# A change to a kernel

A Trainium2 kernel in Tile. Each change is traced through the code before it is run; then its result is given, and at the end why.

## The inputs

From the reference program:

~~~python
D_MODEL = 1024
BATCH = 1
SEQ = 512
DEPTH = 2
DEC_BATCH = 8
DEC_SEQ = 4
PAST_LEN = 256
PAGE_SIZE = 128
N_A_LAYERS = DEPTH // 2
N_B_LAYERS = DEPTH - N_A_LAYERS
D_FF = 2816
D_RNN = D_MODEL
N_RG_BLOCKS = 8
RG_BLOCK = D_RNN // N_RG_BLOCKS
CONV_W = 4
RG_C = 8.0
N_HEADS = 8
HEAD_DIM = D_MODEL // (2 * N_HEADS)
V_DIM = 2 * HEAD_DIM
Q_DIM = N_HEADS * 2 * HEAD_DIM
K_DIM = N_HEADS * 2 * HEAD_DIM
KV_DIM = K_DIM + N_HEADS * V_DIM
PLE_DIM = 256
ROPE_THETA = 10000.0
Q_BLOCK = 128
EPS = 1e-6
kernel_name = "hawk_yoco_diff_attention_step"
~~~

The reference program's inputs, by name, type and shape:

~~~text
x_prompt: float32 [1, 512, 1024]
x_sample: float32 [8, 4, 1024]
p_prompt: float32 [2, 1, 512, 256]
p_sample: float32 [2, 8, 4, 256]
cache_k: float32 [20, 128, 16, 64]
cache_v: float32 [20, 128, 8, 128]
page_table: int32 [8, 2]
state_conv: float32 [1, 8, 3, 1024]
state_rglru: float32 [1, 8, 1024]
ffn1_norm: float32 [2, 1024]
ffn1_w_gu: float32 [2, 1024, 5632]
ffn1_w_down: float32 [2, 2816, 1024]
mix_norm: float32 [2, 1024]
rg_w_in: float32 [1, 1024, 2048]
rg_conv_w: float32 [1, 4, 1024]
rg_conv_b: float32 [1, 1024]
rg_w_a: float32 [1, 8, 128, 128]
rg_b_a: float32 [1, 1024]
rg_w_i: float32 [1, 8, 128, 128]
rg_b_i: float32 [1, 1024]
rg_lambda: float32 [1, 1024]
rg_w_out: float32 [1, 1024, 1024]
kv_norm: float32 [1024]
w_kv: float32 [1024, 2048]
attn_w_q: float32 [1, 1024, 1024]
lambda_q1: float32 [1, 64]
lambda_k1: float32 [1, 64]
lambda_q2: float32 [1, 64]
lambda_k2: float32 [1, 64]
attn_subln: float32 [1, 128]
attn_w_o: float32 [1, 1024, 1024]
ffn2_norm: float32 [2, 1024]
ffn2_w_gu: float32 [2, 1024, 5632]
ffn2_w_down: float32 [2, 2816, 1024]
ple_norm: float32 [2, 1024]
ple_w_gate: float32 [2, 1024, 1024]
ple_w_proj: float32 [2, 256, 1024]
final_norm: float32 [1024]
~~~

## The kernel

This version passes the check below. Parts that the changes do not touch are left out, as marked.

~~~python
import math
from contextlib import ExitStack
import concourse.bass as bass
import concourse.tile as tile
from concourse import mybir
from concourse._compat import with_exitstack
F32 = mybir.dt.float32
F32R = mybir.dt.float32r
I32 = mybir.dt.int32
AF = mybir.ActivationFunctionType
OP = mybir.AluOpType
AX = mybir.AxisListType
PSUM = bass.MemoryType.PSUM
DRAM = bass.MemoryType.DRAM
P = 128
D = 1024
KC = D // P
SEQ = 512
DB = 8
DS = 4
NS = DB * DS
T = SEQ + NS
TA = 256
TB = T - TA
TH = T // 2
# ... lines 26 to 29 left out
NPG = 2
# ... lines 31 to 38 left out
VEC = {}
def _vec_layout():
    at = 0
# ... lines 42 to 53 left out
    at = 0
# ... lines 55 to 60 left out
def trunk_kernel(ctx: ExitStack, tc: tile.TileContext, I, O):
    nc = tc.nc
    pe, dve, act, pool, sp = nc.tensor, nc.vector, nc.scalar, nc.gpsimd, nc.sync
    cp = ctx.enter_context(tc.tile_pool(name="cp", bufs=1))
    wp = ctx.enter_context(tc.tile_pool(name="wp", bufs=3))
    npool = ctx.enter_context(tc.tile_pool(name="np", bufs=2))
    dram = ctx.enter_context(tc.tile_pool(name="dr", bufs=1, space=DRAM))
    psbox = [None]
    def open_pool(name, **kw):
        cm = tc.tile_pool(name=name, reuse_waits="tile", **kw)
        return cm.__enter__(), lambda: cm.__exit__(None, None, None)
    vec = cp.tile([P, NVEC], F32, name="vec")
    x = cp.tile([P, KC, T], F32, name="x")
    class Halves:
# ... lines 75 to 77 left out
        def part(self, q, dtype=F32R):
# ... lines 79 to 83 left out
    ones = cp.tile([P, P], F32, name="ones")
    onesr = cp.tile([P, P], F32R, name="onesr")
# ... lines 86 to 95 left out
    def v(name, k=0):
        at, _ = VEC[name]
        return vec[:, at + k : at + k + 1]
    def vs(name):
        at, n = VEC[name]
        return vec[:, at : at + n]
    def cst(name):
        at, n = CST[name]
# ... lines 104 to 106 left out
    vscr = dram.tile([2, 4, P, D], F32R, name="vscr")
    xscr = dram.tile([P, KC, T], F32, name="xscr")
    vnscr = dram.tile([NS, D], F32, name="vnscr")
    steps = []
    units, keeps, raw, ready = [], [], {}, {}
    def add_unit(unit, keep=None):
        units.append(unit)
        keeps.append(keep)
        return len(units) - 1
    def add(unit, fn, hold=0, keep=None):
        if unit is not None:
            add_unit(unit, keep)
        steps.append((unit, fn, hold, keep))
    waiting = []
    def later(fn, delay=1):
        waiting.append([delay, fn])
    def flush():
        for w in waiting[:]:
            w[0] -= 1
            if w[0] <= 0:
                waiting.remove(w)
                w[1]()
    at = {"dma": 0, "split": 0, "done": 0}
    slow = set()
    done_by = {}
    def load_unit():
        u = units[at["dma"]]
        if isinstance(u, dict):
            u["load"]()
            at["dma"] += 1
# ... lines 137 to 139 left out
        sp.dma_start(t[:, :cols], u.rearrange("p k n -> p (k n)"))
        raw[at["dma"]] = t, cols
        at["dma"] += 1
    def split_unit():
        u = units[at["split"]]
        if isinstance(u, dict):
            ready[at["split"]] = u["split"]()
            at["split"] += 1
            return
        t, cols = raw.pop(at["split"])
        if keeps[at["split"]]:
            h, lo = keeps[at["split"]](cols)
        else:
            h = wp.tile([P, 1024], F32R, tag="wh", name="wh")
            lo = wp.tile([P, 1024], F32R, tag="wl", name="wl")
        done_by[at["split"]] = (split_adding if at["split"] in slow else split)(h[:, :cols], lo[:, :cols], t[:, :cols])
        ready[at["split"]] = h, lo
        at["split"] += 1
    def new_ps(name="ps"):
        return psbox[0].tile([P, 1024], F32, tag="ps", name=name)
    HALF = ((P0, 512, 0, TA), (512, 512 + TB, TA, T))
    def mm3(ps, wh, wl, ks, ah, al, first=True, last=True, halves=HALF):
        n = len(ks)
        for q, (wc, k) in enumerate(ks):
            for s, (w, a) in enumerate(((wh, ah), (wh, al), (wl, ah))):
                for p0, p1, t0, t1 in halves:
                    pe.matmul(
                        ps[:, p0:p1], w[:, wc * P : (wc + 1) * P], a[:, k, t0:t1],
                        start=first and q == 0 and s == 0, stop=last and q == n - 1 and s == 2,
                    )
    def body(ps):
        return ps[:, P0 : P0 + T]
    def split(hi, lo, src, eng=dve):
        first = act.copy(hi, src)
        eng.tensor_tensor(lo, src, hi.bitcast(F32), op=OP.subtract)
        return first
    def split_adding(hi, lo, src):
        first = act.copy(hi, src)
        act.activation(lo, hi.bitcast(F32), AF.Copy, scale=-1.0)
        pool.dma_start(lo.bitcast(F32), src, accum_op=OP.add)
        return first
    def split_gain(hi, lo, src, g):
        act.activation(hi, src, AF.Copy, scale=g)
        dve.scalar_tensor_tensor(lo, src, g, hi.bitcast(F32), op0=OP.mult, op1=OP.subtract)
    def cdma(out, in_, eng=sp):
        eng.dma_start(out.bitcast(F32), in_.bitcast(F32))
    def rsqrt_small(y, var):
        yi = y.bitcast(I32)
        n, nb = var.shape
        t = npool.tile([P, 17], F32, tag="rs_t", name="rs_t")[:n, :nb]
        h = npool.tile([P, 17], F32, tag="rs_h", name="rs_h")[:n, :nb]
        hi = h.bitcast(I32)
        dve.tensor_scalar(hi, var.bitcast(I32), 1, None, op0=OP.logical_shift_right)
        dve.tensor_scalar(yi, hi, -1, 0x5F3759DF, op0=OP.mult, op1=OP.add)
        dve.tensor_scalar(h, var, -0.5, None, op0=OP.mult)
        for _ in range(3):
            dve.tensor_tensor(t, y, y, op=OP.mult)
            dve.tensor_tensor(t, t, h, op=OP.mult)
            dve.scalar_tensor_tensor(y, t, 1.5, y, op0=OP.add, op1=OP.mult)
    norm = {}
    def rsqrt_rows(out, ss, n, count, tr=None):
        nb = n // 32
# ... lines 202 to 208 stand in the diff
        dve.tensor_scalar(var, blocks[:, :, 0], 1.0 / count, EPS, op0=OP.mult, op1=OP.add)
        rsqrt_small(y, var)
        dve.tensor_copy(blocks, y[:, :, None].to_broadcast([np_, nb, 32]))
        return dve.transpose(out, tr)
    def square_in(m, eng=None):
        if m == 0:
            norm["acc"] = npool.tile([P, T], F32, tag="acc", name="acc", bufs=1)
            act.activation(norm["acc"], x[:, 0, :], AF.Square)
        else:
            sq = npool.tile([P, T], F32, tag="sq", name="sq", bufs=1)
# ... lines 219 to 237 stand in the diff
        split_gain(hi[:, m, :], lo[:, m, :], x[:, m, :], v(gain, m))
        square_in(m)
    F = {}
    def operands_begin():
        F["op"], F["closeo"] = open_pool("ffno", bufs=1)
        F["e"] = [F["op"].tile([P, KC // 2, 3, TH], F32R, name=f"e{s}") for s in "hl"]
    def weights_begin():
        F["w"], F["closew"] = open_pool("ffnw", bufs=2)
    def operand_main(m, gain):
        xm = x[:, m, :]
        if m < KC // 2:
            u = (F.get("w") or F["tmp"]).tile([P, T], F32, tag="t2", name="u", bufs=2 if F.get("w") else 1)
            act.copy(u[:, :TH], xm[:, :TH])
            dve.tensor_tensor(u[:, TH:], xm[:, :TH], xm[:, TH:], op=OP.subtract)
            xm = u
        split_gain(xgh[:, m, :], xgl[:, m, :], xm, v(gain, m))
    def operand_more(m, gain):
        k = m - KC // 2
        pp = F.get("w") or F["tmp"]
        bk = pp.tile([P, T], F32, tag="t1", name="bk")
        bm = pp.tile([P, T], F32, tag="t1", name="bm")
        e = pp.tile([P, 3, TH], F32, tag="cc", name="e", bufs=2 if F.get("w") else 1)
        act.activation(bk, x[:, k, :], AF.Copy, scale=v(gain, k))
        act.activation(bm, x[:, m, :], AF.Copy, scale=v(gain, m))
        dve.tensor_tensor(e[:, 0], bm[:, TH:], bk[:, TH:], op=OP.subtract)
        dve.scalar_tensor_tensor(e[:, 1], e[:, 0], -1.0, bk[:, :TH], op0=OP.mult, op1=OP.subtract)
        dve.scalar_tensor_tensor(e[:, 2], e[:, 1], -1.0, bm[:, :TH], op0=OP.mult, op1=OP.subtract)
        split(F["e"][0][:, k], F["e"][1][:, k], e)
    def operand(m, gain, pp=None):
        F["tmp"] = pp
# ... lines 268 to 270 left out
    def second(q, k):
        if q in (1, 5):
            return [t.parts[0][:, k, TH * (q == 5) : TH * (q == 5) + TH] for t in (xgh, xgl)]
        if q in (2, 3):
            return [t.parts[1][:, k, TH * (q == 3) : TH * (q == 3) + TH] for t in (xgh, xgl)]
        return [t[:, k, {7: 0, 6: 1, 4: 2}[q], :] for t in F["e"]]
    def product(ps, q, w, c0, ks=range(KC // 2), first=True):
        wh, wl = w
        for k in ks:
            bh, bl = second(q, k)
            for s, (a, b) in enumerate(((wh, bh), (wh, bl), (wl, bh))):
                pe.matmul(
                    ps, a[:, c0 + k * P : c0 + k * P + P], b,
                    start=first and k == 0 and s == 0, stop=k == KC // 2 - 1 and s == 2, skip_group_check=True,
                )
    def ffn(l, which, gain_out, spill_x=False, beside=None):
# ... lines 287 to 295 stand in the diff
            src = wgu[l, f]
            u = U[f]
            def load():
                u["x"] = wp.tile([P, 1024], F32, tag="raw", name="raw")
                sp.dma_start(u["x"], src[:, 2:4, :].rearrange("p k n -> p (k n)"))
            def take(t):
                u["x"] = t
            def cut():
                hi, lo = pair()
                late_low(hi, lo, u["x"])
                return hi, lo
            return {"load": load, "split": cut, "take": take, "src": src, "open": lambda: True}
        def unit_y(f):
# ... lines 309 to 319 stand in the diff
                late_low(hi, lo, u["r"][:, 0:2, :].rearrange("p k n -> p (k n)"))
                return hi, lo
            return {"load": load, "split": cut, "open": lambda: F.get("w") is not None}
        def unit_z(f):
            u = U[f]
            def cut():
                sum3(f)
# ... lines 327 to 333 stand in the diff
                u["s6"] = dve.tensor_tensor(u["r"][:, 1, :], u["r"][:, 0, :], u["x"][:, :512], op=OP.add)
        def sum3(f):
            u = U[f]
            if "s3" not in u:
                u["s3"] = dve.tensor_tensor(u["r"][:, 3, :], u["r"][:, 1, :], u["x"][:, 512:], op=OP.add)
# ... lines 339 to 345 stand in the diff
        def begin(f):
            u = U[f]
            u["ps"] = new_ps()
            u["b"], u["a_"] = u["ps"][:, :TH], u["ps"][:, 512 : 512 + TH]
            u["cc"] = F["w"].tile([P, 3, TH], F32, tag="cc", name="cc")
        def s0(f):
            u = U[f]
            begin(f)
            product(u["b"], 1, ready[u["ix"]], 0)
# ... lines 355 to 360 stand in the diff
            dve.tensor_tensor(t1[:, TH:], t1[:, TH:], norm["rb"][:, TH:], op=OP.mult)
# ... lines 362 to 368 stand in the diff
            u = U[f]
            product(u["a_"], 2, ready[u["ix"]], 512)
            up_first(f)
            finish()
        def up_first(f):
            u = U[f]
            u["t2"] = F["w"].tile([P, T], F32, tag="t2", name="t2")
            dve.tensor_tensor(u["t2"][:, :TH], u["a_"], u["cc"][:, 0], op=OP.add)
        def s4(f):
            u = U[f]
            product(u["b"], 4, u["w4"], 0, first=False)
            t1 = u["t1"]
            dve.tensor_tensor(t1[:, :TH], u["b"], norm["rb"][:, :TH], op=OP.mult)
            act.activation(t1, t1, AF.Silu, scale=-1.0)
            def hidden():
                t2, q = u["t2"], f - H["a"]
                dve.tensor_tensor(t2, t2, t1, op=OP.mult)
                act.copy(H["hh"][:, q, :], t2)
                later(lambda: dve.tensor_tensor(H["hl"][:, q, :], t2, H["hh"][:, q, :].bitcast(F32), op=OP.subtract), 3 if f < H["b"] - 1 else 1)
            later(hidden, 2 if f < H["b"] - 1 else 1)
        def s5(f):
            u = U[f]
            if f + 1 < H["b"]:
                sum6(f + 1)
            product(u["b"], 6, ready[u["iy"]], 512, first=False)
            act.copy(u["cc"][:, 1], u["b"])
            finish()
        def s6(f):
            u = U[f]
# ... lines 398 to 423 stand in the diff
        def down_done(m, part):
            ps = H.pop(("ps", m))
            t = F["w"].tile([P, T], F32, tag="t1", name="dn")
            dve.scalar_tensor_tensor(t, body(ps), 0.5, norm["rb"], op0=OP.mult, op1=OP.mult)
            dve.tensor_tensor(x[:, m, :], x[:, m, :], t, op=OP.add)
            if part == len(DOWN) - 1:
                x_ready(m, gain_out)
                if spill_x:
                    sp.dma_start(xscr[:, m, :], x[:, m, :])
                if m == KC - 1:
                    H["close"]()
                    F["closew"]()
                    F["closeo"]()
                    F["w"] = None
        def down(m, part):
            a, b = DOWN[part]
            def go(wh, wl):
                H["ps", m] = new_ps()
                w = wh, wl
                if m == 0:
                    H["w0"] = w
                    down_part(0, part, range(a, a + 4), w, True, False)
                    return
                if m == 1:
                    down_part(1, part, range(a, b - 1), w, True, False)
                    for q, y in ((0, H["w0"]), (1, w)):
                        down_part(q, part, [b - 1], y, False, True)
                        down_done(q, part)
                    return
                down_part(m, part, range(a, b), w, True, True)
                down_done(m, part)
                if beside and part == 0 and m == 4:
                    beside()
            return go
        def down_rest(part):
            a, b = DOWN[part]
# ... lines 460 to 471 stand in the diff
                u["ix"], u["iy"], u["iz"] = (add_unit(q(f)) for q in (unit_x, unit_y, unit_z))
# ... lines 473 to 495 stand in the diff
        def begin():
            yp, G["closey"] = open_pool("rgy", bufs=1, side="right")
            rp, G["close"] = open_pool("rg", bufs=2)
            G["pool"] = rp
            G["h"] = rp.tile([P, KC, T], F32, name="hs", bufs=1)
            G["yh"] = yp.tile([P, KC, T], F32R, name="yh")
            G["yl"] = yp.tile([P, KC, T], F32R, name="yl")
            G["sc"] = rp.tile([P, KC, DB, CW - 1], F32, name="sc", bufs=1)
            G["h0"] = rp.tile([P, KC, DB], F32, name="h0", bufs=1)
            G["nc"] = rp.tile([P, KC, DB + 1, CW - 1], F32, name="ncv", bufs=1)
            G["nh"] = rp.tile([P, KC, DB + 1], F32, name="nh", bufs=1)
            G["w"] = rp.tile([P, KC, 2, P], F32, name="wai", bufs=1)
            sp.dma_start(G["sc"], I["state_conv"])
            sp.dma_start(G["h0"], I["state_h"])
            sp.dma_start(G["w"], I["rg_ai"])
        def tmp(tag, bufs=1, cols=T):
# ... lines 512 to 514 left out
        def u_step(m):
            def go(wh, wl):
                if m == 0:
                    begin()
# ... lines 519 to 522 left out
                ps = new_ps()
                mm3(ps, wh, wl, [(k, k) for k in range(KC)], xgh, xgl)
                if m == 0:
                    norm_done()
                rb = norm["rb"]
                pb = body(ps)
                dve.tensor_tensor(ue[:, 3 : 3 + SEQ], pb[:, :SEQ], rb[:, :SEQ], op=OP.mult)
                dve.tensor_tensor(ues[:, :, 3:7], steps_of(pb), steps_of(rb), op=OP.mult)
# ... lines 531 to 543 left out
                later(rest)
            return go
        def rg_step(m):
            def go():
                cv = G.pop(("cv", m))
# ... lines 549 to 551 left out
                for q, (bias, s) in enumerate((("ba", r), ("bi", g))):
                    ps = new_ps()
                    for p0, p1, t0, t1 in HALF:
                        pe.matmul(ps[:, p0:p1], G["w"][:, m, q, :], cv[:, t0:t1], start=True, stop=True)
                    act.activation(s, body(ps), AF.Sigmoid, bias=v(bias, m))
                act.activation(t, r, AF.Tanh, scale=spc[:, m : m + 1])
                G["ch", m] = r, g, t
                later(lambda: dve.tensor_tensor(g, g, cv, op=OP.mult))
# ... lines 560 to 568 left out
                later(lambda: chain(m - 1))
                later(lambda: chain(m), 2)
            return go
        def chain(m):
            e, g, t = G.pop(("ch", m))
            s = G.pop(("s", m))
# ... lines 575 to 587 left out
            if m == KC - 1:
                sp.dma_start(O["conv"], G["nc"].rearrange("p k b s -> p (k b s)"))
                sp.dma_start(O["h"], G["nh"].rearrange("p k b -> p (k b)"))
        def gate_step(m):
            def go(wh, wl):
                ps = new_ps()
                mm3(ps, wh, wl, [(k, k) for k in range(KC)], xgh, xgl)
                g, z = tmp("gg", 2), tmp("gz")
                dve.tensor_tensor(g, body(ps), norm["rb"], op=OP.mult)
# ... lines 597 to 650 left out
    B = {}
    def ple_begin(l, final):
        B["pool"], B["close"] = open_pool(f"ple{l}", bufs=2)
        pp = B["pool"]
# ... lines 655 to 663 left out
    def ple_final(l):
        kept = {}
        def part(q):
            if q is None:
                return slice(P0, P0 + T), slice(0, T), T, HALF
            p0, p1, t0, t1 = HALF[q]
# ... lines 670 to 675 left out
        def gate(m, q):
            pr, tr, n, halves = part(q)
            def go(wh=None, wl=None):
# ... lines 679 to 684 left out
                if m == 0:
                    norm_done()
                    B["rb"] = norm["rb"]
                    B["acc"] = B["pool"].tile([P, T], F32, name="facc", bufs=1)
# ... lines 689 to 691 left out
                dve.tensor_tensor(z, ps[:, pr], B["rb"][:, tr], op=OP.mult)
                act.activation(z, z, AF.Sigmoid)
            return go
        def proj(m, q):
            pr, tr, n, halves = part(q)
            def go(wh=None, wl=None):
# ... lines 698 to 705 left out
                acc = B["acc"][:, tr]
                if m == 0:
                    act.activation(acc, xm, AF.Square)
                else:
                    sq = B["pool"].tile([P, T], F32, tag="fsq", name="fsq")[:, :n]
# ... lines 711 to 717 left out
        def store(q):
            pr, tr, n, _ = part(q)
            def go():
                ps = new_ps("ss")[:, :n]
                pe.matmul(ps, ones, B["acc"][:, tr], start=True, stop=False)
                pe.matmul(ps, ones, B["sq", q], start=False, stop=True)
                rb = B["pool"].tile([P, T], F32, tag="frb", name="frb")[:, :n]
# ... lines 725 to 742 left out
    def ple(l):
        def proj(m):
            def go(wh, wl):
                pp = new_ps()
                mm3(pp, wh, wl, [(0, 0), (1, 1)], B["ph"], B["pl"])
                z = B["z"]
                dve.tensor_tensor(z, z, body(pp), op=OP.mult)
                dve.tensor_tensor(x[:, m, :], x[:, m, :], z, op=OP.add)
                x_ready(m, "kv", B["kh"], B["kl"])
                if m == KC - 1:
                    B["close"]()
            return go
        def gate(m):
            def go(wh, wl):
                if m == 0:
                    ple_begin(l, False)
                ps = new_ps()
                mm3(ps, wh, wl, [(k, k) for k in range(KC)], xgh, xgl)
                if m == 0:
                    norm_done()
                    for k in range(2):
                        split(B["ph"][:, k, :], B["pl"][:, k, :], B["p"][:, k, :])
                z = B["z"] = B["pool"].tile([P, T], F32, tag="z", name="z")
                dve.tensor_tensor(z, body(ps), norm["rb"], op=OP.mult)
# ... lines 767 to 771 left out
    def rope_tables(pp, scale):
        cr = pp.tile([P, T], F32, name="cr", bufs=1)
        sr = pp.tile([P, T], F32, name="sr", bufs=1)
        sp.dma_start(cr, I["cos"])
        sp.dma_start(sr, I["sin"])
        for r in (cr, sr):
            if scale == 1.0:
                dve.tensor_tensor(r, r, norm["rb"], op=OP.mult)
            else:
                dve.scalar_tensor_tensor(r, r, scale, norm["rb"], op0=OP.mult, op1=OP.mult)
        return cr, sr
    def rope(pp, psa, psb, cr, sr):
        o1 = pp.tile([P, T], F32, tag="o1", name="o1")
        o2 = pp.tile([P, T], F32, tag="o2", name="o2")
        t = pp.tile([P, T], F32, tag="ot", name="ot", bufs=1)
        dve.tensor_tensor(o1, body(psa), cr, op=OP.mult)
        dve.tensor_tensor(t, body(psb), sr, op=OP.mult)
        dve.tensor_tensor(o1, o1, t, op=OP.subtract)
        dve.tensor_tensor(o2, body(psa), sr, op=OP.mult)
        dve.tensor_tensor(t, body(psb), cr, op=OP.mult)
        dve.tensor_tensor(o2, o2, t, op=OP.add)
        return o1, o2
    def spill(pp, scr, o, e):
        h = pp.tile([P, SEQ], F32R, tag="sph", name="sph", bufs=2)
        lo = pp.tile([P, SEQ], F32R, tag="spl", name="spl", bufs=2)
        split(h, lo, o[:, :SEQ])
        for s, t in ((0, h), (1, lo)):
            for hc in range(4):
                cdma(scr[s, e, :, hc, :], t[hc * 32 : (hc + 1) * 32, :])
    def shared_kv():
        def kstep(c):
            j, e = divmod(c, 2)
            def go(wh, wl):
                if c == 0:
                    operands_begin()
                    B["pool"], B["close"] = open_pool("rope", bufs=2)
                pp = B["pool"]
                ps = new_ps()
                mm3(ps, wh, wl, [(k, k) for k in range(KC)], B["kh"], B["kl"])
                operand(c, "ffn11", pp)
                if c == 1:
                    norm_done()
                    B["cr"], B["sr"] = rope_tables(pp, 1.0)
                if c == 4:
                    rt = B["rt"] = B["kv"].tile([P, 5], F32, name="rt", bufs=1)
                    pt = new_ps()
                    for q, (t0, t1) in enumerate(TC):
                        pe.transpose(pt[:, q * P : (q + 1) * P], norm["rb"][:, t0:t1], ident)
# ... lines 820 to 823 left out
                os = rope(pp, B["psa"], ps, B["cr"], B["sr"])
                for s, o in enumerate(os):
                    pool.tensor_copy(knew[:, 2 * j + s, :], o[:, SEQ:])
                    sp.dma_start(O["k"][2 * j + s], o)
                    spill(pp, kscr[j], o, s)
                if c == KC - 1:
                    B["close"]()
# ... lines 831 to 833 left out
        def vstep(nh, kk):
            def go(wh, wl):
                pp = B["kv"]
                if kk == 0:
                    B["vps"] = [new_ps() for _ in range(3)]
                banks = [B["vps"][c // 2][:, (c % 2) * 512 : (c % 2) * 512 + 512] for c in range(5)]
                for q in range(2):
                    k = 2 * kk + q
                    wv = slice(q * 512, (q + 1) * 512)
                    for c, (t0, t1) in enumerate(TC):
                        for s, (a, w) in enumerate(((B["kh"], wh), (B["kh"], wl), (B["kl"], wh))):
                            pe.matmul(banks[c], a[:, k, t0:t1], w[:, wv], start=k == 0 and s == 0, stop=k == KC - 1 and s == 2)
                if kk < 3:
# ... lines 847 to 853 stand in the diff
                        split(vh, vl, vo)
                        sp.dma_start(O["v"][c * P : (c + 1) * P, cols], vo)
                        cdma(vscr[0, c, :, cols], vh)
                        cdma(vscr[1, c, :, cols], vl)
                    else:
                        sp.dma_start(O["v"][SEQ:, cols], vo[P - NS :, :])
                        sp.dma_start(vnscr[:, cols], vo[P - NS :, :])
                if nh == 1:
                    B["closek"]()
            return go
        for c in range(KC):
            add(I["wk"][c], kstep(c))
# ... lines 866 to 868 left out
    def attention(gain_out):
# ... lines 870 to 883 left out
        def small(shape, tag, bufs=2):
            return A["x"].tile(shape, F32, tag=tag, name=tag, bufs=bufs)
        def gather(n, t=None):
            which, b = n // DB, ORDER[n % DB]
            for g in range(NPG):
                ins = pool.indirect_dma_start(
# ... lines 890 to 892 left out
                if t in A["paced"]:
                    tc.add_manual_dep(ins.ins, A["paced"][t].ins.name, SYNC, reason="pace of the gathers")
        ORDER = (0, 2, 4, 6, 1, 3, 5, 7)
        def load_head(h):
            j, h2 = divmod(h, 2)
            k = A["x"].tile([P, 2, 2, SEQ], F32R, tag="kst", name="kst", bufs=2)
            src = kscr[j].rearrange("s e d c t -> (e d) s c t")[:, :, 2 * h2 : 2 * h2 + 2, :]
            for r in (k[:64], k[64:]):
                cdma(r, src)
# ... lines 902 to 906 left out
        def begin():
            xp, A["closex"] = open_pool("attx", bufs=1)
            A["x"] = xp
            A["z"] = xp.tile([P, KC, 4, 48], F32, name="z")
            A["nmask"] = xp.tile([P, NS], F32, name="nmask")
            A["hm"] = xp.tile([P, 4], F32, name="hm")
            A["page"] = xp.tile([P, 2048], F32, name="page")
            A["a"], A["closea"] = open_pool("atta", bufs=2)
            ap_ = A["a"]
            tr = A["tri"] = ap_.tile([P, 2, 512], F32, tag="pr", name="trif")[:, 0, :384]
            A["mask"] = ap_.tile([P, 384], F32R, name="mask", bufs=1)
            A["idr"] = ap_.tile([P, P], F32R, name="idr", bufs=1)
            A["sel"] = ap_.tile([P, P], F32, name="sel", bufs=1)
            sp.dma_start(tr, cst("tri"))
            for n in ("nmask", "hm", "sel"):
                sp.dma_start(A[n], cst(n))
            A["dth"] = ap_.tile([P, 1664], F32R, name="dth", bufs=1)
            A["dtl"] = ap_.tile([P, 1664], F32R, name="dtl", bufs=1)
            for t in (A["dth"], A["dtl"]):
                pool.memset(t[:, 1408:1536].bitcast(F32), 0.0)
            A["q"], A["closeq"] = open_pool("attq", bufs=1)
            pool.memset(A["z"], 0.0)
            for n in range(3):
                gather(n)
        def mix_begin():
            for j in range(4):
                sp.dma_start(vn(j), vnscr[:, j * 256 : j * 256 + 256])
            load_head(1)
            load_values(0)
            A["od"] = [norm["acc"][:, :SEQ], norm["rb"][:, :SEQ]]
            act.copy(A["mask"], A["tri"])
            act.copy(A["idr"], ident)
            psbox[1]()
            A["ps"], A["closeps"] = open_pool("attps", bufs=1, space=PSUM)
            A["g"], A["closeg"] = open_pool("attg", bufs=1, space=PSUM)
        def qstep(c):
            j, e = divmod(c, 2)
            def go(wh, wl):
                if c == 0:
                    begin()
                qp = A["q"]
                if c < 3:
                    ps = new_ps()
                elif c == 3:
                    ps = A["ps"].tile([P, 2, 512], F32, tag="s", name="s", bufs=2).rearrange("p a b -> p (a b)")
# ... lines 952 to 961 left out
                if e == 0:
                    A["or"] = [qp.tile([P, T], F32R, tag=n, name=n, bufs=2) for n in ("o1", "o2")]
                    os = A["os"] = [o.bitcast(F32) for o in A["or"]]
                    def first():
# ... lines 966 to 968 left out
                else:
# ... lines 970 to 975 left out
                    def third(s):
# ... lines 977 to 979 left out
                        lo = ors[s][:, :SEQ]
# ... lines 981 to 1020 left out
            new = A["ps"].tile([P, 512], F32, tag="o", name="new")
# ... lines 1022 to 1031 left out
            sn = A["ps"].tile([P, 512], F32, tag="o", name="sn")
# ... lines 1033 to 1069 left out
        def combine():
            pt = A["g"].tile([P, 4 * NPG, P], F32, tag="w", name="cmb")
            nt = A["ps"].tile([P, 512], F32, tag="o", name="cmn")
# ... lines 1073 to 1082 left out
            for g in range(NPG):
                for par in range(2):
# ... lines 1085 to 1088 left out
                    src = t.rearrange("p (j g b r i) -> p j g b r i", j=4, g=NPG, r=2, i=8)[:, :, g, :, par, :]
# ... lines 1090 to 1126 left out
        def requests_out():
            ps = A["ps"].tile([P, 512], F32, tag="o", name="sdt")
            for j in range(4):
                pe.transpose(ps[:, j * P : j * P + P], A["sod"][:, j, :], ident)
            d, sq = A["sd"]
            src = ps.rearrange("p (j i) -> p j i", i=32)[:, :, :16]
            act.activation(sq.rearrange("p (j i) -> p j i", i=16), src, AF.Square)
            act.copy(d.rearrange("p (j i) -> p j i", i=16), src)
        def requests_norm():
            d, sq = A["sd"]
            ss = A["ps"].tile([P, 512], F32, tag="o", name="sss")
            pe.matmul(ss[:, :256], ones, sq, start=True, stop=True)
            tr = A["c"].tile([P, 256], F32, name="str")
# ... lines 1140 to 1143 left out
            for g in range(2):
                for q in range(2):
                    hi, lo = (t.parts[q][:, g::2, SEQ:].rearrange("p j (b q) -> p j b q", q=DS) for t in (xgh, xgl))
# ... lines 1147 to 1151 left out
            S = A["ps"].tile([P, 2, 512], F32, tag="s", name="s", bufs=2)
# ... lines 1153 to 1181 left out
        def s3(h, i):
            n = (i + 1) * P
            d = A.pop(("d", h, i))
            dt = A["ps"].tile([P, 512], F32, tag="dt", name="dt")
# ... lines 1186 to 1189 left out
            src = dt[:, :n].rearrange("p (k q) -> p k q", q=P)
            act.copy(blocks(A["dth"]), src)
            dve.tensor_tensor(blocks(A["dtl"]), src, blocks(A["dth"]).bitcast(F32), op=OP.subtract)
        def s4(h):
            vt = A.pop(("v", h))
            A.pop(("k", h))
            o = A["ps"].tile([P, 512], F32, tag="o", name="o")
# ... lines 1197 to 1203 left out
            sq = npool.tile([P, T], F32, tag="sq", name="osq", bufs=1)[:, :SEQ]
# ... lines 1205 to 1209 left out
        def head_sum(h):
            ss = A["ps"].tile([P, 512], F32, tag="o", name="ss")
# ... lines 1212 to 1214 left out
            if q == 0:
                A["tr"] = npool.tile([P, T], F32, tag="tr", name="tr", bufs=1)[:, :SEQ] if g < 2 else A["a"].tile([P, 512], F32, tag="dd", name="trl")
# ... lines 1217 to 1224 left out
            bc = A["ps"].tile([P, 512], F32, tag=("o", "dt", "dt")[GROUP[h][0]], name="bc")
# ... lines 1226 to 1247 left out
        t0 = 11
# ... lines 1249 to 1261 left out
        def tick(t):
            def go():
# ... lines 1264 to 1267 left out
                for fn, a in plan.get(t, ()):
                    if fn in (s4, load_head, load_values):
                        fn(*a)
                if rest:
                    rest()
                if 0 <= t - 2 < n:
                    s3(*todo[t - 2])
                if t >= t0:
# ... lines 1276 to 1278 left out
                for fn, a in plan.get(t, ()):
                    if fn not in (s4, load_head, load_values):
                        with ExitStack() as order:
                            if fn == head_out and a[0] == NH - 1 and 1:
                                order.enter_context(tc.issue_after(done_by[base + EARLY].ins))
                            fn(*a)
                if t < t0 and not 0:
# ... lines 1286 to 1292 left out
                    ps = A["ps"].tile([P, 2, 512], F32, tag="s", name="s", bufs=2).rearrange("p a b -> p (a b)")
# ... lines 1294 to 1296 left out
        def early_more():
            for m in range(EARLY):
                mm3(*A["w", m], [(k, k) for k in range(4, 7)], xgh, xgl, first=False, last=False)
        base = len(units) + KC
# ... lines 1301 to 1304 left out
        def early_done():
            for m in range(EARLY):
                mm3(*A["w", m], [(7, 7)], xgh, xgl, first=False)
# ... lines 1308 to 1313 left out
            psbox[0], psbox[1] = open_pool("ps", bufs=4, space=PSUM)
            operands_begin()
            weights_begin()
        def o_done(m, ps):
            dve.tensor_tensor(x[:, m, :], body(ps), x[:, m, :], op=OP.add)
            square_in(m)
# ... lines 1320 to 1324 left out
        def ostep(m):
            def go(wh, wl):
                ps = new_ps()
# ... lines 1328 to 1346 left out
    def start():
        psbox.append(None)
        psbox[0], psbox[1] = open_pool("ps", bufs=4, space=PSUM)
        act.dma_start(vec, I["vec"])
        operands_begin()
        weights_begin()
        first = [wp.tile([P, 1024], dt, tag=n, name=n) for n, dt in (("raw", F32), ("wh", F32R), ("wl", F32R))]
        half = [slice(0, 512), slice(512, 1024)]
        wx = units[0]["src"]
        def load_half(hf):
            sp.dma_start(first[0][:, half[hf]], wx[:, 2 + hf])
        def split_half(hf):
            raw0, h, lo = (t[:, half[hf]] for t in first)
            split(h, lo, raw0)
        for k in range(KC):
            sp.dma_start(x[:, k, :], I["x"][:, k, :])
            if k in (0, 4):
# ... lines 1364 to 1369 stand in the diff
        dve.memset(ones, 1.0)
        dve.tensor_copy(onesr, ones)
        act.activation(smallt, ones[:, 0:1], AF.Silu)
        warm = new_ps("warm")
        for _ in range(12):
            pe.matmul(warm[:, :P], ones, ones, start=True, stop=True)
        for k in range(KC):
            operand(k, "ffn10")
            if k in (0, 4):
# ... lines 1379 to 1386 stand in the diff
        tp, tclose = open_pool("tab", bufs=1)
        pt = tp.tile([P, DB * NPG], I32, name="pt", bufs=1)
        io = tp.tile([P, DB * NPG], I32, name="io", bufs=1)
        pool.dma_start(pt, I["page_table"].to_broadcast([P, DB * NPG]))
        pool.iota(io, pattern=[[0, DB * NPG]], base=0, channel_multiplier=1)
        dve.tensor_scalar(pt, pt, PAGE, None, op0=OP.mult)
        dve.tensor_tensor(idx, pt, io, op=OP.add)
        lv = tp.tile([P, 4, HD], F32, name="lv", bufs=1)
        pool.dma_start(lv, I["lams"].to_broadcast([P, 4 * HD]).rearrange("p (a d) -> p a d", a=4))
        n = KC + 2
        e = tp.tile([P, n], F32, name="e_in", bufs=1)
# ... lines 1398 to 1411 left out
        dve.tensor_scalar(fl, fl, magic, None, op0=OP.subtract)
# ... lines 1413 to 1439 left out
        dve.tensor_tensor(l1, g[:, KC + 1 : KC + 2], g[:, KC : KC + 1], op=OP.subtract)
        dve.tensor_scalar(l1, l1, LAM0, None, op0=OP.subtract)
# ... lines 1442 to 1444 left out
    def begin_tables():
        with tc.issue_after(norm["ins"].ins):
# ... lines 1447 to 1449 left out
    recurrent("ffn20")
    ffn(0, "ffn2", "ple0")
    ple(0)
    shared_kv()
    ffn(1, "ffn1", "mix1", spill_x=True)
    attention("ffn21")
    ffn(1, "ffn2", "ple1")
    ple_final(1)
    n = len(units)
    def may_load():
        if at["dma"] >= n:
# ... lines 1461 to 1467 stand in the diff
            while at["dma"] <= at["split"]:
                load_unit()
            split_unit()
        while may_load():
            load_unit()
    for u, fn, hold, _ in steps:
        if u is None and not hold:
            flush()
            fn()
            continue
        pump(hold)
        flush()
        if u is None:
            fn()
            continue
        fn(*ready.pop(at["done"]))
        at["done"] += 1
    psbox[1]()
def kernel(**inputs):
# ... lines 1487 to 1506 left out
    perm = np.arange(D).reshape(4, 4, 2, 32).transpose(0, 2, 1, 3).reshape(-1)
    A = {}
    A["x"] = tok(f["x_prompt"], f["x_sample"], D)
# ... lines 1510 to 1518 left out
    A["wk"] = tiled(f["w_kv"][:, :D][:, perm])
    A["wv"] = np.ascontiguousarray(f["w_kv"][:, D:].reshape(4, 2, P, 2, 512).transpose(3, 0, 2, 1, 4))
# ... lines 1521 to 1524 left out
    A["cache_k"] = np.ascontiguousarray(ck.transpose(0, 4, 6, 2, 3, 5, 1)).reshape(npool_ * PAGE, D)
    A["cache_v"] = np.ascontiguousarray(f["cache_v"].reshape(npool_ * PAGE, D))
# ... lines 1527 to 1544 left out
        at, n = CST[name]
# ... lines 1546 to 1551 left out
    rb, rc, rq = r // 16, (r // 4) % 2, r % 4
    kb, ks = np.arange(NS) // DS, np.arange(NS) % DS
    put("nmask", np.where((kb[None] == rb[:, None]) & (ks[None] <= rq[:, None]), 0.0, NEG))
# ... lines 1555 to 1559 left out
    put("sel", (r % 32 == 0)[:, None] * np.ones((1, P)))
    A["cst"] = cst
    outs = {
        "y": (P, KC, T), "k": (KC, P, T), "v": (T, D), "conv": (P, KC * (DB + 1) * (CW - 1)), "h": (P, KC * (DB + 1)),
    }
    nc = _bacc.Bacc("TRN2", target_bir_lowering=False, num_devices=1)
    ins = {n: nc.dram_tensor(f"in_{n}", a.shape, _mybir.dt.from_np(a.dtype), kind="ExternalInput").ap() for n, a in A.items()}
    res = {n: nc.dram_tensor(f"out_{n}", s, F32, kind="ExternalOutput").ap() for n, s in outs.items()}
    with _tile.TileContext(nc) as tc:
        trunk_kernel(tc, ins, res)
# ... lines 1570 to 1584 left out
~~~

## The check

Each version is built for the chip and then run in the instruction-level simulator with its race detector on. The run must end, and the outputs must be finite and agree with the reference within bounds. A version can fail by a data race, a semaphore race, a deadlock, NaN or inf, wrong values, a read of memory that it has not written, or a refusal by the build. The simulator fills memory that was never written with NaN and refuses most reads of bytes that still belong to an earlier tile. Tile gives a tile its slot at its first write; tiles of one tag take their slots in the order in which the code first writes them, while other ready work may be reordered; a deadlock over slots is found when the kernel is built.

## Change 1, to the kernel above

~~~diff
--- before.py
+++ after.py
@@ -202,7 +202,8 @@
         np_ = out.shape[0]
         if ss is not None:
             tr = npool.tile([P, T], F32, tag="tr", name="tr", bufs=1)[:, :n]
-            norm["read"] = dve.transpose(tr, ss)
+            for a, t0, t1 in ss if isinstance(ss, list) else [(ss, 0, n)]:
+                dve.transpose(tr[:, t0:t1], a)
         var = npool.tile([P, 17], F32, tag="rs_v", name="rs_v")[:np_, :nb]
         y = npool.tile([P, 17], F32, tag="rs_y", name="rs_y")[:np_, :nb]
         blocks = tr.rearrange("p (c j) -> p c j", j=32)
@@ -219,19 +220,27 @@
             act.activation(sq, x[:, m, :], AF.Square)
             (eng or (dve if m == KC - 1 else pool)).tensor_tensor(norm["acc"], norm["acc"], sq, op=OP.add)
         norm["old"] = True
-    def norm_done():
-        if not norm["old"]:
-            return
+    def norm_done(sums=None):
+        squares = norm.pop("squares", None)
+        if squares is None:
+            if not norm["old"]:
+                return
+            hi = npool.tile([P, T], F32R, tag="sq", name="acch", bufs=1)
+            lo = npool.tile([P, T], F32R, tag="tr", name="accl", bufs=1)
+            split(hi, lo, norm["acc"])
         norm["old"] = False
-        hi = npool.tile([P, T], F32R, tag="sq", name="acch", bufs=1)
-        lo = npool.tile([P, T], F32R, tag="tr", name="accl", bufs=1)
-        split(hi, lo, norm["acc"])
-        ps = new_ps("ss")
-        for s, a in enumerate((hi, lo)):
-            for p0, p1, t0, t1 in HALF:
-                pe.matmul(ps[:, p0:p1], onesr, a[:, t0:t1], start=s == 0, stop=s == 1)
+        if sums is None:
+            ps = new_ps("ss")
+            sums = [ps[:, p0:p1] for p0, p1, _, _ in HALF]
+        for out, (_, _, t0, t1) in zip(sums, HALF):
+            if squares is None:
+                for s, a in enumerate((hi, lo)):
+                    pe.matmul(out, onesr, a[:, t0:t1], start=s == 0, stop=s == 1)
+            else:
+                for k in range(KC):
+                    pe.matmul(out, ones, squares[:, k, t0:t1], start=k == 0, stop=k == KC - 1)
         rb = npool.tile([P, T], F32, tag="rb", name="rb", bufs=1)
-        norm["ins"] = rsqrt_rows(rb, body(ps), T, D)
+        norm["ins"] = rsqrt_rows(rb, [(out, t0, t1) for out, (_, _, t0, t1) in zip(sums, HALF)], T, D)
         norm["rb"] = rb
     def x_ready(m, gain, hi=None, lo=None):
         hi, lo = (xgh, xgl) if hi is None else (hi, lo)
@@ -287,9 +296,9 @@
         wgu, wdn = I[f"{which}_gu"], I[f"{which}_dn"]
         U = [{} for _ in range(FC)]
         H = {}
-        def late_low(hi, lo, src):
+        def late_low(hi, lo, src, delay=2):
             act.copy(hi, src)
-            later(lambda: dve.tensor_tensor(lo, src, hi.bitcast(F32), op=OP.subtract))
+            later(lambda: dve.tensor_tensor(lo, src, hi.bitcast(F32), op=OP.subtract), delay)
         def pair(cols=1024):
             return [wp.tile([P, 1024], F32R, tag=n, name=n)[:, :cols] for n in ("wh", "wl")]
         def unit_x(f):
@@ -309,11 +318,9 @@
             src = wgu[l, f]
             u = U[f]
             def load():
-                r = u["r"] = F["w"].tile([P, 4, 512], F32, tag="r", name="r")
+                r = u["r"] = F["w"].tile([P, 4, 512], F32, tag="r", name="r", bufs=3)
                 sp.dma_start(r[:, 0:4:2, :], src[:, 1:3, :])
                 pool.dma_start(r[:, 0:4:2, :], src[:, 0:2, :], accum_op=OP.add)
-                u["a"] = F["w"].tile([P, 512], F32, tag="a", name="a")
-                sp.dma_start(u["a"], src[:, 0, :])
             def cut():
                 sum6(f)
                 hi, lo = pair()
@@ -327,7 +334,10 @@
                 hi, lo = pair()
                 late_low(hi, lo, u["r"][:, 2:4, :].rearrange("p k n -> p (k n)"))
                 return hi, lo
-            return {"load": lambda: None, "split": cut, "open": lambda: True}
+            def load():
+                u["a"] = F["w"].tile([P, 512], F32, tag="a", name="a")
+                sp.dma_start(u["a"], wgu[l, f][:, 0, :])
+            return {"load": load, "split": cut, "open": lambda: True}
         def sum6(f):
             u = U[f]
             if "s6" not in u:
@@ -339,7 +349,7 @@
         def low4(f):
             u = U[f]
             u["w4"] = [F["w"].tile([P, 512], F32R, tag=n, name=n, bufs=1) for n in ("w4h", "w4l")]
-            late_low(*u["w4"], u["a"])
+            late_low(*u["w4"], u["a"], 1)
         def finish():
             ready.pop(at["done"])
             at["done"] += 1
@@ -355,6 +365,8 @@
             act.copy(u["cc"][:, 0], u["b"])
         def s1(f):
             u = U[f]
+            if f + 1 < H["b"]:
+                sum3(f + 1)
             product(u["b"], 7, ready[u["iz"]], 0, first=False)
             t1 = u["t1"] = F["w"].tile([P, T], F32, tag="t1", name="t1")
             dve.tensor_tensor(t1[:, TH:], u["b"], u["cc"][:, 2], op=OP.add)
@@ -362,7 +374,7 @@
             finish()
         def s2(f):
             u = U[f]
-            u["c"] = new_ps()[:, :TH]
+            u["c"] = (u["pc"] if "pc" in u else new_ps())[:, :TH]
             product(u["c"], 5, ready[u["iy"]], 0)
             act.copy(u["cc"][:, 2], u["c"])
         def s3(f):
@@ -398,26 +410,46 @@
             product(u["c"], 3, ready[u["iz"]], 512, first=False)
             dve.tensor_tensor(u["t2"][:, TH:], u["c"], u["cc"][:, 1], op=OP.add)
             low4(f)
-        def first_cycle(f):
-            u = U[f]
-            begin(f)
-            u["c"] = new_ps()[:, :TH]
+        def first_products():
+            u = U[0]
+            while waiting:
+                flush()
+            begin(0)
+            u["pc"] = new_ps()
+            u["c"] = u["pc"][:, :TH]
             for k in range(KC // 2):
                 product(u["b"], 1, ready[u["ix"]], 0, [k])
-                product(u["c"], 5, ready[u["iy"]], 0, [k])
+                if "squares" not in norm:
+                    product(u["c"], 5, ready[u["iy"]], 0, [k])
             act.copy(u["cc"][:, 0], u["b"])
-            act.copy(u["cc"][:, 2], u["c"])
             for k in range(KC // 2):
                 product(u["a_"], 2, ready[u["ix"]], 512, [k])
-                product(u["c"], 3, ready[u["iz"]], 512, [k], first=False)
-                product(u["b"], 6, ready[u["iy"]], 512, [k], first=False)
-            up_first(f)
+                if "squares" in norm:
+                    product(u["c"], 5, ready[u["iy"]], 0, [k])
+                if k == 0 and "squares" not in norm:
+                    act.copy(u["cc"][:, 2], u["c"])
+            if "squares" in norm:
+                act.copy(u["cc"][:, 2], u["c"])
+            up_first(0)
             finish()
+        def second_products():
+            u = U[1]
+            begin(1)
+            ps = U[1]["pc"] = new_ps()
+            sums = (U[0]["pc"][:, 512 : 512 + TA], ps[:, 512 : 512 + TB])
+            product(u["b"], 1, ready[u["ix"]], 0)
+            act.copy(u["cc"][:, 0], u["b"])
+            product(U[0]["c"], 3, ready[U[0]["iz"]], 512, first=False)
+            product(u["a_"], 2, ready[u["ix"]], 512)
+            up_first(1)
+            norm_done(sums)
+        def first_rest():
+            u = U[0]
+            product(u["b"], 6, ready[u["iy"]], 512, first=False)
             act.copy(u["cc"][:, 1], u["b"])
+            dve.tensor_tensor(u["t2"][:, TH:], u["c"], u["cc"][:, 1], op=OP.add)
+            low4(0)
             finish()
-            dve.tensor_tensor(u["t2"][:, TH:], u["c"], u["cc"][:, 1], op=OP.add)
-            low4(f)
-            norm_done()
         def down_part(m, part, ks, w, first, last):
             a, b = DOWN[part]
             mm3(H["ps", m], *w, [(k - a, k - a) for k in ks], H["hh"], H["hl"], first, last)
@@ -460,12 +492,14 @@
             down_part(0, part, range(a + 4, b - 1), H["w0"], False, False)
         def group(a, b):
             H["a"], H["b"] = a, b
+            H["order"] = tc.manual_schedule(engines={mybir.EngineType.PE, mybir.EngineType.DVE, mybir.EngineType.Activation})
+            H["order"].__enter__()
             if a == 0:
-                hp, H["close"] = open_pool("ffnh", bufs=1, side="right")
+                hp, H["close"] = F.pop("h", None) or open_pool("ffnh", bufs=1, side="right")
                 H["hh"] = hp.tile([P, KC, T], F32R, name="hh")
-                H["hl"] = hp.tile([P, KC, T], F32R, name="hl")
-        def step(fn, *args):
-            add(None, lambda: fn(*args), -1)
+                H["hl"] = hp.tile([P, KC, T], F32R, tag="hl", name="hl")
+        def step(fn, *args, hold=-1):
+            add(None, lambda: fn(*args), hold)
         for part, (a, b) in enumerate(DOWN):
             for f in range(a, b):
                 u = U[f]
@@ -473,23 +507,28 @@
                 if f == a:
                     add(None, lambda a=a, b=b: group(a, b))
                 if f == 0:
-                    step(first_cycle, 0)
+                    step(first_products)
                     continue
-                step(s0, f)
+                if f == 1:
+                    step(second_products)
+                    step(first_rest)
+                else:
+                    step(s0, f)
                 if f > a:
                     step(s1, f - 1)
                 step(s2, f)
-                step(s3, f)
+                step(s3 if f > 1 else finish, *([f] if f > 1 else []))
                 if f > a:
                     step(s4, f - 1)
                 step(s5, f)
                 step(s6, f)
             step(s1, b - 1)
             add(wdn[l, 0][:, a:b, :], down(0, part))
-            step(s4, b - 1)
-            step(down_rest, part)
+            step(s4, b - 1, hold=1)
+            add(None, lambda: H.pop("order").__exit__(None, None, None))
+            step(down_rest, part, hold=1)
             for m in range(1, KC):
-                add(wdn[l, m][:, a:b, :], down(m, part))
+                add(wdn[l, m][:, a:b, :], down(m, part), int(m == 1))
     def recurrent(gain_out):
         G = {}
         AI = ("ba", "bi")
@@ -847,7 +886,7 @@
                     return
                 cols = slice(nh * 512, (nh + 1) * 512)
                 for c in range(5):
-                    vo = pp.tile([P, 512], F32, tag="vo", name="vo")
+                    vo = F["w"].tile([P, 3, TH], F32, tag="cc", name="vo").rearrange("p a t -> p (a t)")[:, :512]
                     dve.tensor_scalar(vo, banks[c], B["rt"][:, c : c + 1], None, op0=OP.mult)
                     if c < 4:
                         vh, vl = (F["w"].tile([P, T], F32R, tag=n, name=n)[:, :512] for n in ("t1", "t2"))
@@ -1364,6 +1403,7 @@
                 load_half(k // 4)
             if k == 3:
                 units[1]["load"]()
+        units[2]["load"]()
         units[0]["take"](first[0])
         at["dma"], at["split"] = 3, 1
         ready[0] = first[1:]
@@ -1379,8 +1419,10 @@
                 split_half(k // 4)
             if k == 6:
                 split_unit()
+        F["h"] = open_pool("ffnh", bufs=1, side="right")
+        norm["squares"] = F["h"][0].tile([P, KC, T], F32, tag="hl", name="squares")
         for k in range(KC):
-            square_in(k, pool if k in () else dve)
+            act.activation(norm["squares"][:, k, :], x[:, k, :], AF.Square)
         pool.dma_start(ident, cst("ident"))
         pool.dma_start(smallc, I["cst"][:, CST["c0"][0] : CST["c0"][0] + 4])
     def tables():
@@ -1461,7 +1503,7 @@
             return False
         u = units[at["dma"]]
         if isinstance(u, dict):
-            return at["dma"] < at["split"] + 6 and u["open"]()
+            return at["dma"] < at["split"] + 9 and u["open"]()
         return at["dma"] < at["split"] + 3
     def pump(hold):
         while at["split"] < min(n, at["done"] + 3 - max(hold, 0)):
~~~

### Trace

Step 1. The hunks in order.
- `rsqrt_rows`: takes a list of PSUM slices and does two transposes into `tr`; `norm["read"]` goes.
- `norm_done(sums)`: takes optional PSUM targets, and an optional fp32 `squares` operand against `ones`.
- `late_low`: gains `delay=2`; it was the `later` default of 1. It writes the `wl` half of a weight pair.
- `unit_y` / `unit_z`: `r` gets 3 bufs; the load of `a` moves to the z unit.
- `low4`: keeps delay 1.
- `s1`: `sum3(f + 1)`. `s2`: reuses `u["pc"]`.
- `first_cycle` becomes `first_products`, `second_products` and `first_rest`.
- `group`: manual schedule for PE, DVE and Activation; pool `ffnh` may already be open, and `hl` shares its tag with `squares`.
- Step list: new steps, with some `hold=1`.
- `vo`: moves to tag `cc` of `F["w"]`.
- `start`: loads unit 2 and writes `squares`. `may_load`: look-ahead 9.

Step 2. `rsqrt_rows`: are the pieces legal? T = 544, TA = 256, TB = 288. Both widths are multiples of 32, so the 32×32 blocks tile `tr[:, 0:256]` and `tr[:, 256:544]` exactly, giving 17 blocks. The only printed write of `norm["read"]` goes; a reader in left-out lines cannot be checked.

Step 3. `norm_done` with `sums`: which banks? `U[0]["pc"][:, 512:768]` is the second bank of a tile whose first bank holds `c` (272 columns). `U[1]["pc"][:, 512:800]` is likewise a second bank. A `start=True` matmul clears bits only in its own 2 KiB bank, as the Trainium skill says of the zero region, so the sum in `U[0]["c"]` (q5, then q3 with `first=False`) survives. Four tiles are live, `ps` and `pc` of f = 0 and 1, against `bufs=4`. `s0(2)` asks for a fifth after `s4(0)`, where tile 0 has had its last read. That fits.

Step 4. `squares`: eight activations write all of [P, 8, 544] before the matmuls read it. `hl` takes the slot only when `hidden` first writes it, after `norm_done`. `norm["old"]` is not consulted at the first call because `squares` is present. Closed.

Step 5. `late_low` with delay 2: is each low half written before it is read? The machinery is `w[0] -= 1; if w[0] <= 0: ... w[1]()`. A step with a unit or a nonzero hold runs `pump(hold)`, `flush()`, then `fn()`. An entry made in that pump with delay 1 runs in the same step's flush. With delay 2 it falls to 1 there and runs only in the next step's flush. A unit split in the pump of step N therefore has its `wl` from step N+1 on.

Step 6. Middle trip, f ≥ 2, numbering units x = 3f, y = 3f+1, z = 3f+2. Before `s5(f-1)` done = 3f-2, so the pump splits x(f). The flush before `s6(f-1)` emits its low half, and `s0(f)` reads it later. Before `s6(f-1)` done = 3f-1, so y(f) is split; it is read in `s2(f)`, two steps on. After `s1(f-1)` done = 3f; z(f) is split before `s2(f)`, emitted before `s3`, and read in `s6`. The steady state holds.

Step 7. First trip of the first ffn. `start` leaves split = 1, then `split_unit()` makes it 2. The pump before `first_products` has done = 0 and bound 3, so z(0) = unit 2 is split and split = 3. `while waiting: flush()` inside the function drains every low half. Units 0, 1 and 2 are whole. At its end one `finish()` gives done = 1.

Step 8. Next step: `step(second_products)`, hold -1. `pump(-1)` has bound 1 + 3 - 0 = 4, so it splits unit 3 = x(1) now. `cut` calls `late_low(hi, lo, u["x"])`, which emits `act.copy(hi, src)` and queues the subtract with delay 2. `flush()` takes 2 to 1 and runs nothing. Then `second_products` runs `product(u["b"], 1, ready[u["ix"]], 0)` with `u = U[1]`.

Step 9. Could x(1) have been split earlier? The bound is done + 3, and done stayed 0 until the last line of `first_products`. That function pumps nothing after its `finish()`. Nor does `second_products` drain `waiting`; only `first_products` has that loop. So `product` reaches `(wl, bh)`, the third pair, with `wl` a fresh tile from `pair()` that no instruction has yet written. `product(u["a_"], 2, ready[u["ix"]], 512)` reads its other half the same way. The subtract is emitted only in the flush before `first_rest`, as a write after those reads.

Step 10. Does the scheduler mend this? Dependencies follow access order in the code, so the late subtract becomes a write after a read, and the manual order on PE and DVE keeps it behind. A tile gets its slot at its first write, and here the first use is a read. Whatever the slot holds is unwritten for this tile or an earlier tile's bytes, such as x(0)'s low half. The same happens in each later ffn, as the same counts recur.

Step 11. Remaining places. `sum3(f + 1)` in `s1(f)`: y(f+1) was cut before `s6(f)`, so `r[:, 1]` exists; for f = 0 it is made by `sum6(1)` only if y(1) is already cut. Done = 2 after `first_rest` gives bound 5, so the pump before `s1(0)` cuts unit 4 = y(1). Closed.

Look-ahead 9 emits a fourth `raw` and `r` load and further `a` loads. Those wait on SP for reads that need only units already queued ahead of them, so no cycle shows. `vo` reads just the 512 columns it writes. The space total cannot be formed from the printed lines: `r` adds 8 KiB, and left-out constants decide the rest.

Step 12. Weighing. The low half of unit x(1) being read before any write is certain on every schedule, and it is met at the second step of the first ffn. The space sum is only a possibility. The forecast is that the version fails on a read of a tile that has not been written.

Verdict before the run: it reads memory that it has not written, or goes out of bounds (chance of passing: 8 in 100).

### Result

The version read memory that it had not written, or went out of bounds.

~~~text
RuntimeError: Attempt to read data for sbuf tensor wl_306 (id: 66) accessed memory that's potentially conflicting with
  - wl_109 (line 1392, id: 28)
~~~

## Trying a fix

Steps 8 and 9 found this fault: `wl_306` is the low half of x(1), unit 3, read by `second_products` before its subtract is emitted. With three buffers of tag `wl`, it takes the slot of `wl_109`, the low half from `start`. The subtract must come first.

~~~diff
--- before.py
+++ after.py
@@ -434,4 +434,6 @@
             finish()
         def second_products():
+            while waiting:
+                flush()
             u = U[1]
             begin(1)
~~~

The pump before `second_products` adds only unit 3, so the drain emits just its low half, after the last read of x(0) in `first_products` and before the new products. Recounting up to `s1(1)`: y(1) is cut before `s1(0)` and whole at `s2(1)`; z(1) and x(2) are whole before `s6(1)` and `s0(2)`. No tile is added. A fault in left-out lines or a race over the shared `hl` slot remains possible, but looks unlikely. Chance of passing: 84 in 100.

The patched version passed the check.

The pass confirms that the early read of `wl_306` is gone and that no fault behind it shows; the patched version was not run on a chip. The patch cures the fault. It gives up the two-flush delay of the low half for x(1) alone, because `begin(1)` and its products now follow that subtract. Passing a delay of 1 to `late_low` for this unit would also place it in time, in the flush after the pump; no run tried that.

## Why change 1 failed

Dependencies follow the order in which the code issues accesses, so a queued write protects a read only if a flush issues it first. The rule rests on the code's `pump`, `flush`, `fn` order and the stated first-write slot rule. In the earlier kernel the default delay of 1 let the flush after the pump issue the subtract before the step ran. A chip would be harmed too: by the code, the matmuls that read `wl` would take the old bytes as the low half of x(1)'s weights.

The trace in hindsight. The forecast was right, by the real cause. Steps 5, 8 and 9 decided it, and step 10 named the conflicting bytes.
Step 6 is false in "Before `s5(f-1)` done = 3f-2, so the pump splits x(f)" and "The flush before `s6(f-1)` emits its low half": done reaches 3f-2 after `s3(f-1)`, or `finish` for f = 2, so from the third f of a group on the pump before `s4(f-2)` splits x(f) and the flush before `s5(f-1)` emits it. Only for the second f of a later group, where there is no `s4(f-2)` step, do the two sentences hold. Its "two steps on" is also a miscount: `s0(f)`, `s1(f-1)` and `s2(f)` follow `s6(f-1)`, so y(f) is read three steps on, which does no harm.
Step 4 is false in "when `hidden` first writes it": `hidden` writes `hh` and only queues the write of `hl`.
The patched version keeps the extra `r` buffer, so the space doubt of step 11 is settled for the build. Step 2 left readers of `norm["read"]` to left-out lines. Step 12 miscounts in "the second step of the first ffn": the `group` step and `first_products` come before `second_products`, which is the third; the fault it names is the same.

To carry over. When a deferred write gets a longer delay or the step order changes, count for each unit the flushes between its split and its first read, above all at the first steps, where a read can follow the split in the same step.
